# A change to a kernel

A Trainium2 kernel in raw Bass. Each change is traced through the code before it is run; then its result is given, and at the end why.

## The inputs

From the reference program:

~~~python
D_MODEL = 1024
BATCH = 1
SEQ = 128
DEPTH = 1
DEC_BATCH = 1
DEC_SEQ = 512
PAST_LEN = 256
GRID_W = 64
D_ATTN = D_MODEL // 2
HEAD_DIM = 64
N_HEADS_A = D_ATTN // HEAD_DIM
WIN_ROWS = 8
WIN_COLS = 16
D_POOL = D_MODEL // 4
POOL_WINDOWS = (2, 4, 8, 16)
POOL_GROUP_DIM = D_POOL // len(POOL_WINDOWS)
D_CONV = D_MODEL // 4
CONV_WIDTH = 31
D_MIX = D_ATTN + D_POOL + D_CONV
D_IN = 3 * D_ATTN + D_POOL + 2 * D_CONV
N_EXPERTS = 16
N_GROUPS = 4
EXPERTS_PER_GROUP = N_EXPERTS // N_GROUPS
TOP_K = 2
D_FF = 512
EPS = 1e-6
kernel_name = "hybrid_natten_pool_conformer_moe_diffusion_step"
_drawn_inputs = setup_inputs
def setup_inputs(seed: int = 0) -> dict:
    key = jax.random.key(seed)
    ks = jax.random.split(key, 32)
    def nrm(k, shape, s):
        return jax.random.normal(k, shape, jnp.float32) * s
    return {
        "x_prompt": nrm(ks[0], (BATCH, SEQ, D_MODEL), 1.0),
        "x_sample": nrm(ks[1], (DEC_BATCH, DEC_SEQ, D_MODEL), 1.0),
        "cache_k": nrm(ks[2], (DEC_BATCH, DEPTH, PAST_LEN, N_HEADS_A, HEAD_DIM), 1.0),
        "cache_v": nrm(ks[3], (DEC_BATCH, DEPTH, PAST_LEN, N_HEADS_A, HEAD_DIM), 1.0),
        "c": nrm(ks[4], (DEC_BATCH, D_MODEL), 1.0),
        "c_ctx": nrm(ks[5], (D_MODEL,), 1.0),
        "w_ada": nrm(ks[6], (DEPTH, D_MODEL, 6 * D_MODEL), 0.5 * D_MODEL ** -0.5),
        "b_ada": nrm(ks[7], (DEPTH, 6 * D_MODEL), 0.02),
        "norm1_g": 1.0 + nrm(ks[8], (DEPTH, D_MODEL), 0.1),
        "norm2_g": 1.0 + nrm(ks[9], (DEPTH, D_MODEL), 0.1),
        "w_in": nrm(ks[10], (DEPTH, D_MODEL, D_IN), D_MODEL ** -0.5),
        "w_out": nrm(ks[11], (DEPTH, D_MIX, D_MODEL), D_MIX ** -0.5),
        "rpb": nrm(ks[12], (DEPTH, N_HEADS_A, 2 * WIN_ROWS - 1, 2 * WIN_COLS - 1), 0.1),
        "pool_w": nrm(ks[13], (DEPTH, len(POOL_WINDOWS), POOL_GROUP_DIM, POOL_GROUP_DIM), POOL_GROUP_DIM ** -0.5),
        "pool_scale": 1.0 + nrm(ks[14], (DEPTH, D_POOL), 0.1),
        "conv_w": nrm(ks[15], (DEPTH, CONV_WIDTH, D_CONV), CONV_WIDTH ** -0.5),
        "conv_b": nrm(ks[16], (DEPTH, D_CONV), 0.02),
        "conv_ln_g": 1.0 + nrm(ks[17], (DEPTH, D_CONV), 0.1),
        "conv_ln_b": nrm(ks[18], (DEPTH, D_CONV), 0.02),
        "conv_pw_w": nrm(ks[19], (DEPTH, D_CONV, D_CONV), D_CONV ** -0.5),
        "conv_pw_b": nrm(ks[20], (DEPTH, D_CONV), 0.02),
        "w_router": nrm(ks[21], (D_MODEL, N_EXPERTS), D_MODEL ** -0.5),
        "b_router": nrm(ks[22], (N_EXPERTS,), 0.01),
        "moe_w_gate": nrm(ks[23], (DEPTH, N_EXPERTS, D_MODEL, D_FF), D_MODEL ** -0.5),
        "moe_w_up": nrm(ks[24], (DEPTH, N_EXPERTS, D_MODEL, D_FF), D_MODEL ** -0.5),
        "moe_w_down": nrm(ks[25], (DEPTH, N_EXPERTS, D_FF, D_MODEL), D_FF ** -0.5),
        "final_g": 1.0 + nrm(ks[26], (D_MODEL,), 0.1),
    }
def setup_inputs(seed=0):
    import zlib
    import numpy as np
    out = dict(_drawn_inputs(seed))
    spreads = {}
    factors = {'cache_k': 3.01,
     'rpb': 8.0,
     'pool_scale': 2.688,
     'conv_b': 6.061,
     'conv_ln_g': 2.879,
     'conv_ln_b': 6.258,
     'conv_pw_b': 8.0}
    for name, (base, spread) in spreads.items():
        noise = np.random.default_rng([zlib.crc32(name.encode()), seed]).standard_normal(out[name].shape)
        drawn = base * np.exp(spread * noise) if base else spread * noise
        out[name] = __import__('jax').numpy.asarray(drawn.astype(out[name].dtype))
    for name, factor in factors.items():
        out[name] = (out[name] * factor).astype(out[name].dtype)
    return out
~~~

## The kernel

This version passes the check below. Parts that the changes do not touch are left out, as marked.

~~~python
from contextlib import ExitStack
import numpy as np
import concourse.bass as bass
from concourse import mybir
from concourse.alu_op_type import AluOpType as ALU
ACT = mybir.ActivationFunctionType
F32 = mybir.dt.float32
U32 = mybir.dt.uint32
I32 = mybir.dt.int32
AX = mybir.AxisListType
P = 128
D = 1024
KD = D // P
NCTX = 128
NLAT = 512
NTOK = NLAT + NCTX
# ... lines 17 to 23 left out
NE, NG, EPG = 16, 4, 4
DFF = 512
FC = DFF // P
# ... lines 27 to 32 left out
LC = NLAT + 2 * HALO + NCTX + 2 * HALO
CTXP = NLAT + 2 * PADP
# ... lines 35 to 51 stand in the diff
CO, _o = {}, 0
for _n, _w in CW:
# ... lines 54 to 104 left out
def fill_plan(evacuation):
    plan = [(("vec",), "D")]
# ... lines 107 to 116 left out
    plan += [(("k", m), "A") for m in range(4)] + [(("kc",), "A"), (("adT", 6), "A"), (("ada", 7), "A")]
    plan += [(("mu",), "D"), (("muc",), "D")]
    plan += [(("v", m), "A") for m in range(2)] + [(("var",), "D"), (("varc",), "D")]
    plan += [(("v", m), "A") for m in range(2, 4)] + [(("vc",), "A"), (("adT", 7), "A"), (("ada", 8), "A")]
    plan += [(("ko",), "A"), (("pl", 0), "A"), (("pl", 1), "A"), (("plc",), "A"), (("adT", 8), "A")]
    for j in range(STEPS):
# ... lines 123 to 129 stand in the diff
    for i in range(1, TT + LAG):
        if 1 < i < TT:
            plan.append((("wo", i, 0), "D"))
        if i >= LAG:
            plan += [(("hT", i - LAG, 0), "A"), (("hT", i - LAG, 1), "A")]
        if i < TT:
            plan.append((("wo", i, 1), "D"))
        if i >= TT:
            plan += [(("lgT", i - TT), "A"), (("lg", i - TT), "A")]
    plan += [(("rank",), "D"), (("first",), "D"), (("table",), "D")]
    return plan
# ... lines 141 to 154 stand in the diff
ORDER = [("ada", 0), ("ada", 2), ("in", 3), ("ada", 1), ("ada", 3), ("in", 4), ("ada", 4), ("ada", 5), ("in", 0),
         ("ada", 6), ("in", 1), ("in", 2), ("ada", 7), ("ada", 8), ("ada", 9), ("ada", 10), ("ada", 11), ("out", 0),
         ("out", 1)]
SLOT = [0, 1, 2, 0, 1, 0, 1, 2, 1, 0, 2, 1, 0, 2, 1, 0, 2, 1, 0]
LOADS = [(key, key if key[0] == "ada" else LAST[key[1]] if key[0] == "in" else ("wo", TT - 1, 1)) for key in ORDER]
# ... lines 160 to 164 left out
def build(nc, t):
    ctx = ExitStack()
    def sb(name, shape, dt=F32):
        return ctx.enter_context(nc.sbuf_tensor(name, shape, dt))
    def sem(name):
        return ctx.enter_context(nc.semaphore(name))
    bank = [ctx.enter_context(nc.psum_tensor(f"bank{i}", [P, 512], F32)) for i in range(8)]
    slots = sb("slots", [P, 3, 4096])
    x = sb("x", [P, TT, D])
    ra = sb("ra", [P, KD * NTOK])
# ... lines 175 to 188 left out
    ridx = sb("ridx", [P, NT], U32)
# ... lines 190 to 199 left out
    ident = K("ident")
    hT = ra[:, :].rearrange("p (k n) -> p k n", k=KD)
    bc = ra[:, 0:4096].rearrange("p (b n) -> p b n", b=4)
    cuts, o = [], 0
# ... lines 204 to 211 left out
    at = cuts[7]
# ... lines 213 to 224 left out
    before = rb[:, 13568 + 10 * NT:13568 + 10 * NT + (TT + 1) * NE]
# ... lines 226 to 236 left out
    mrow = re[0:64, 5312:5440]
# ... lines 238 to 242 left out
    yo = re[:, 0:2048].rearrange("p (b n) -> p b n", b=2)
    gs = re[:, 2048:3072].rearrange("p (b n) -> p b n", b=2)
# ... lines 245 to 259 stand in the diff
    x_in = [sem(f"x_in{i}") for i in range(TT)]
    h2_out = [sem(f"h2_out{i}") for i in range(2)]
# ... lines 262 to 266 left out
        def link(ins):
            n[0] += 1
            ins.then_inc(S[name], 1)
            eng.wait_ge(S[name], n[0])
        return link
    def filled(eng, *key):
        eng.wait_ge(S["psum_full"], NTH[key] + 1)
        return bank[BANK[key]]
    def emptied(eng, *key):
        eng.wait_ge(S["evac_a" if WHO[key] == "A" else "evac_d"], TURN[key])
# ... lines 277 to 282 left out
    def ge(eng, s, n):
        if not (isinstance(n, int) and n <= 0):
            eng.wait_ge(S[s] if isinstance(s, str) else s, n)
# ... lines 286 to 299 left out
    def turn(i, b):
        return 2 * i + b if isinstance(i, int) else NE
# ... lines 302 to 315 left out
    def _(sp):
        sp.dma_start(cst[:, :], t["consts"]).then_inc(S["cst_in"], 16)
        for n, (key, _) in enumerate(LOADS):
# ... lines 319 to 323 left out
            if n == 6:
                sp.dma_start(pww[:, :, :], t["conv_pw_w"][0].rearrange("(k p) n -> p k n", p=P)).then_inc(S["small_in"], 16)
                sp.dma_start(wr, t["w_router"].rearrange("(k p) n -> p k n", p=P)).then_inc(S["small_in"], 16)
                sp.dma_start(br, t["b_router"].rearrange("(a n) -> a n", a=1).to_broadcast([P, NE])).then_inc(S["small_in"], 16)
# ... lines 328 to 331 left out
            if BEFORE[n] is not None:
                sp.wait_ge(S["psum_full"], NTH[LOADS[BEFORE[n]][1]] + 1)
            kind, j = key
            if kind == "ada":
                src = t["w_ada"][0].rearrange("(k p) n -> p k n", p=P)[:, :, 512 * j:512 * j + 512]
            elif kind == "in":
# ... lines 338 to 347 stand in the diff
                    sp.dma_start(rest, cuts[11][0:P - c, :].unsqueeze(1).to_broadcast([P - c, len(at_q), D])).then_inc(
                        S["zeros_out"], 16)
# ... lines 350 to 359 left out
        for q in range(3):
            sp.wait_ge(S["psum_full"], NTH[LOADS[NLOAD - 3 + q][1]] + 1)
# ... lines 362 to 366 left out
        def store(b, tile):
            sp.wait_ge(S["y_evac_a"], tile + 1)
            sp.wait_ge(S["y_evac_d"], tile + 1)
# ... lines 370 to 375 stand in the diff
                sp.dma_start(t["yd"][row:row + 64, 512 * h:512 * h + 512],
                             yo[64 * h:64 * h + 64, b, 0:512]).then_inc(y_out[b], 16)
            if cap(tile) == 96:
                for q in range(4):
                    sp.dma_start(t["yd"][row + 64:row + 96, 256 * q:256 * q + 256],
                                 yo[32 * q:32 * q + 32, b, 512:768]).then_inc(y_out[b], 16)
        for tile in range(NE - 2):
# ... lines 383 to 387 left out
            sp.wait_ge(S["gu_full"], tile * 2 + 1)
            load(b, 0, e)
            sp.wait_ge(S["gu_full"], tile * 2 + 2)
# ... lines 391 to 395 left out
        def load_more(b, tile, n):
            at_n = slice(n + 1, n + 2) if isinstance(n, int) else bass.ds(n + 1, 1)
            e = sp.value_load(oi[0:1, at_n], min_val=0, max_val=NE - 1)
            sp.wait_ge(S["gu_full"], tile * 2 + 1)
            load(b, 0, e)
            sp.wait_ge(S["gu_full"], tile * 2 + 2)
# ... lines 402 to 417 left out
        with sp.If(more > 2):
            with sp.Fori(1, MAXOV // 2) as i:
                over_pair(i)
# ... lines 421 to 426 stand in the diff
            if c < 4:
                sp.dma_start(tile_rows(t["y_sample"][0])[c], fy[:, c, 1, :]).then_inc(S["out_done"], 16)
# ... lines 429 to 432 left out
    def _(act):
        link = chained(act, "act_chain")
        sc = nc.scalar
        def evac(out, in_, func=ACT.Copy, last=True, **kw):
            ins = sc.activation(out, in_, func, **kw)
            if last:
                ins.then_inc(S["evac_a"], 1)
        o = 0
        for name, rows in VR:
# ... lines 442 to 444 left out
            act.dma_start(vrow[o:o + rows, :], src.rearrange("(a p) -> a p", p=P)).then_inc(S["vec_in"], 16)
# ... lines 446 to 449 left out
        sc.activation(cond[:, :, 1], V("c"), ACT.Silu).then_inc(S["cond_ready"], 1)
        def ada(j):
# ... lines 452 to 455 left out
        def adT(j):
# ... lines 457 to 466 left out
        sc.activation(ss[:, 1, :], ss[:, 0, :], ACT.Sqrt).then_inc(S["sqrt_ready"], 1)
# ... lines 468 to 511 left out
        def swish():
# ... lines 513 to 517 left out
            ins.then_inc(S["act_ready"], 1)
        emptied(act, "muc")
        sc.activation(sg[:, :, 0:NLAT], acc[:, :, 0:NLAT], ACT.Square)
        sc.activation(sg[:, :, NLAT:NTOK], acc[:, :, CTXC:CTXC + NCTX], ACT.Square).then_inc(S["sq_ready"], 1)
        for j in range(4):
            b = filled(act, "v", j)
            evac(vl[:, j, :, 0:DH], b[:, :].rearrange("p (h e) -> p h e", h=H))
            if j == 2:
                emptied(act, "varc")
                sc.activation(rs, rs, ACT.Sqrt).then_inc(S["sd_ready"], 1)
# ... lines 528 to 542 left out
        def pw(m):
            b = filled(act, "pw", m)
            evac(ungroup(mT[:, 6 + m, 0:NLAT]), group(b[:, :]), ACT.Identity, bias=V("conv_pw_b")[:, m:m + 1])
        def pwc():
# ... lines 547 to 550 left out
        def modT():
            b = filled(act, "modT")
            evac(mrow, b[0:64, 0:P])
        beside = {"pw": pw, "pwc": pwc, "ada": ada, "adT": adT, "modT": modT}
        def aT(i):
            b = filled(act, "aT", i)
            evac(mT[:, 0:4, i * P:(i + 1) * P], b[:, :].rearrange("p (m n) -> p m n", m=4))
        act.wait_ge(S["zeros_out"], 16 * 3)
        for j in range(STEPS):
# ... lines 560 to 563 left out
            for u in (2 * j, 2 * j + 1) if j < PAIRS else ():
                act.wait_ge(S["smax_done"], u + 1)
# ... lines 566 to 572 left out
        for j in range(2):
            emptied(act, "Sc", j)
            sc.activation(pr[:, j, :], pr[:, j, :], ACT.Exp).then_inc(S["expc_done"], 1)
        for j in range(2):
            act.wait_ge(S["pv_done"], PAIRS)
            b = filled(act, "PTc", j)
            evac(pts[:, j, :], b[:, :])
        def rms2(i):
# ... lines 581 to 583 left out
            sc.activation(junk2, x[:, i, :], ACT.Square, accum_out=ss[:, 0, i:i + 1]).then_inc(S["ssq2_ready"], 1)
            act.wait_ge(S["ms2_ready"], i + 1)
            sc.activation(ss[:, 1, i:i + 1], ss[:, 0, i:i + 1], ACT.Sqrt).then_inc(S["sqrt2_ready"], 1)
# ... lines 587 to 608 left out
        def xt_out(i, b):
            c = cap(turn(i, b))
            act.wait_ge(S["xt_full"], i * 4 + (2 * b + 1))
            ge(act, "gu_full", i * 4 + (2 * b - 2))
            sc.activation(xt[:, b, 0:4, 0:c], bank[0][:, :].rearrange("p (k n) -> p k n", k=4)[:, :, 0:c],
# ... lines 614 to 623 stand in the diff
            w = 128 if c == 64 else 256
            sc.activation(hidT[:, b, 0:w], bank[6][:, 0:w], ACT.Copy).then_inc(S["hidT_evac_a"], 1)
            act.wait_ge(S["y_full"], i * 4 + (2 * b + 1))
# ... lines 627 to 632 stand in the diff
        over_tiles(act, tiles)
        def gate(c):
            act.wait_ge(fy_in[c], 32)
            sc.activation(fy[:, c, 0, :], fy[:, c, 0, :], ACT.Copy, scale=wts[:, 0, c:c + 1]).then_inc(S["first_ready"], 1)
        gate(0)
        gate(1)
        for d in range(TT):
            act.wait_ge(S["x2_ready"], d + 1)
            sc.activation(fy[:, d, 1, :], x[:, d, :], ACT.Square, accum_out=ss[:, 0, d:d + 1]).then_inc(S["ssq3_ready"], 1)
# ... lines 642 to 644 left out
            sc.activation(ss[:, 1, d:d + 1], ss[:, 0, d:d + 1], ACT.Sqrt).then_inc(S["sqrt3_ready"], 1)
    @block.vector
    def _(dve):
        link = chained(dve, "dve_chain")
        v = nc.vector
        def evac(out, in_):
            v.tensor_copy(out, in_).then_inc(S["evac_d"], 1)
# ... lines 652 to 654 left out
        v.tensor_scalar(ss[:, 0, :], ss[:, 0, :], 1.0 / D, EPS, ALU.mult, ALU.add).then_inc(S["ms_ready"], 1)
# ... lines 656 to 691 left out
        for key, a, w in (("mu", 0, NLAT), ("muc", CTXC, NCTX)):
# ... lines 693 to 695 left out
            ins.then_inc(S["evac_d"], 1)
        for key, a, w in (("var", 0, NLAT), ("varc", NLAT, NCTX)):
            b = filled(dve, key)
            v.tensor_scalar(rs[:, a:a + w], b[:, 0:w], 1.0 / 256, EPS, ALU.mult, ALU.add).then_inc(S["evac_d"], 1)
# ... lines 700 to 705 left out
        def norm(u):
            dve.wait_ge(S["pv_done"], PAIRS + 4 * (u + 1))
# ... lines 708 to 710 left out
            v.tensor_tensor(at.rearrange("p (q j e) -> p j q e", q=4, j=2)[:, u], ob[:, :, 0:DH],
                            rw[:, 32 + 4 * u:36 + 4 * u].unsqueeze(2).to_broadcast([P, 4, DH]), ALU.mult).then_inc(S["o_free"], 1)
        def spread(tile):
            emptied(dve, "S", 8 * tile + 7)
            one = rw[:, 8 * tile:8 * tile + 8]
            link(v.reciprocal(one, st[:, 0, 8 * tile:8 * tile + 8]))
            if tile == 0:
                dve.wait_ge(S["kcache_out"], 16)
            else:
                filled(dve, "R", tile - 1)
            v.tensor_copy(at.rearrange("p (h e) -> p h e", h=H),
                          one.unsqueeze(2).to_broadcast([P, H, DH])).then_inc(S["spread_ready"], 1)
# ... lines 723 to 731 stand in the diff
            link(v.tensor_reduce(st[:, 0, 4 * j:4 * j + 4], four, AX.X, ALU.max))
            filled(dve, "PT", 2 * PAIRS - 4 + j)
            v.tensor_tensor(pr[:, j, :].rearrange("p (h n) -> p h n", h=4), four,
                            st[:, 0, 4 * j:4 * j + 4].unsqueeze(2).to_broadcast([P, 4, P]),
                            ALU.subtract).then_inc(S["evac_d"], 1)
        def add_mixed(i, hf):
            if (i, hf) == (0, 0):
                dve.wait_ge(S["bc_in"], 16 * 4)
# ... lines 740 to 742 left out
            v.tensor_tensor(x[:, i, cols], x[:, i, cols], b[:, :], ALU.add).then_inc(S["evac_d"], 1)
        beside = {"Sc": prompt_scores, "wo": add_mixed}
        for j in range(STEPS):
            for u in (2 * j, 2 * j + 1) if j < PAIRS else ():
                b = filled(dve, "S", u)
                link(v.tensor_reduce(st[:, 0, u:u + 1], b[:, 256:512], AX.X, ALU.max))
                dve.wait_ge(S["bm_ready"], u + 1)
                link(v.tensor_tensor_reduce(b[:, 0:256], b[:, 0:256], bm[:, u % 4, :], 1.0, st[:, 0, u:u + 1],
                                            ALU.add, ALU.max, st[:, 1, u:u + 1]))
                v.tensor_scalar(st[:, 2, u:u + 1], st[:, 1, u:u + 1], -1.0, None, ALU.mult).then_inc(S["smax_done"], 1)
# ... lines 753 to 759 left out
        for i in range(TT):
# ... lines 761 to 767 left out
            v.tensor_scalar(ss[:, 0, i:i + 1], ss[:, 0, i:i + 1], 1.0 / D, EPS, ALU.mult, ALU.add).then_inc(S["ms2_ready"], 1)
# ... lines 769 to 839 left out
        ex, rk, ofs, jt, row, til, ov, tt_, sl = (q10[:, q] for q in range(9))
# ... lines 841 to 845 left out
        rank, rows = cnt, misc[:, 0:NE]
        v.tensor_copy(rows, b[:, 2 * n:2 * n + NE])
        link(v.tensor_copy(rank, b[:, 0:n]))
        v.tensor_tensor(rank, rank, b[:, n:2 * n], ALU.add).then_inc(S["evac_d"], 1)
        emptied(dve, "rank")
        def rows_of(at_row):
            for k in range(2):
                v.tensor_tensor(rowhot[:, k * TT:(k + 1) * TT, :], K("iota").unsqueeze(1).to_broadcast([P, TT, P]),
                                at_row[:, k].unsqueeze(2).to_broadcast([P, TT, P]), ALU.is_equal).then_inc(S["rows_hot"], 1)
        pick(rk, three(rank))
        v.tensor_tensor(firsthot.rearrange("p (k i) e -> p k i e", k=2),
                        hot.rearrange("p k (i e) -> p k i e", i=TT)[:, :, :, 0:2],
                        K("tok").unsqueeze(1).unsqueeze(3).to_broadcast([P, 2, TT, 2]), ALU.mult).then_inc(S["tiles_hot"], 1)
        rows_of(rk)
        tab = room[:, 0:48].rearrange("p (t e) -> p t e", t=3)
        base, capy, off = tab[:, 0], tab[:, 1], tab[:, 2]
        key, excess, nov, upto, small = (room[:, o:o + NE] for o in (48, 64, 80, 96, 112))
        pairs = room[:, 128:128 + 196].rearrange("p (a b) -> p a b", a=14)
        order, late = base[:, 2:NE], small[:, 2:NE]
# ... lines 865 to 867 left out
        link(v.tensor_tensor(pairs, key[:, 2:NE].unsqueeze(1).to_broadcast([P, 14, 14]),
                             key[:, 2:NE].unsqueeze(2).to_broadcast([P, 14, 14]), ALU.is_gt))
        link(v.tensor_reduce(order, pairs, AX.X, ALU.add))
        b = filled(dve, "first")
        evac(ridx[:, 0:2], b[:, 0:2])
# ... lines 873 to 878 stand in the diff
        link(v.tensor_tensor(excess, rows, capy, ALU.subtract))
        over5 = room[:, 128:208].rearrange("p (e q) -> p e q", q=5)
        link(v.tensor_tensor(over5, excess.unsqueeze(2).to_broadcast([P, NE, 5]),
                             K("thr")[:, 0:5].unsqueeze(1).to_broadcast([P, NE, 5]), ALU.is_gt))
# ... lines 883 to 899 left out
        link(v.tensor_scalar(ov, ov, 0.0, None, ALU.is_ge))
        link(v.scalar_tensor_tensor(sl, jt, float(P), cp, ALU.mult, ALU.add))
        link(v.tensor_tensor(sl, sl, ov, ALU.mult))
        link(v.tensor_tensor(row, rk, sl, ALU.subtract))
        link(v.tensor_tensor(tt_, ofs, jt, ALU.add))
# ... lines 905 to 910 stand in the diff
        link(v.tensor_tensor(th, K("iota")[:, 0:NT].unsqueeze(1).unsqueeze(1).to_broadcast([P, 2, TT, NT]),
                             til.unsqueeze(3).to_broadcast([P, 2, TT, NT]), ALU.is_equal))
        v.tensor_tensor(th, th, K("tok").unsqueeze(1).unsqueeze(3).to_broadcast([P, 2, TT, NT]),
                        ALU.mult).then_inc(S["tiles_hot"], 1)
        rows_of(row)
# ... lines 916 to 931 left out
        v.tensor_copy(oi[:, 0:1 + MAXOV + 14], names).then_inc(S["oi_ready"], 1)
# ... lines 933 to 942 left out
        def xt_out(i, b):
# ... lines 944 to 946 left out
            v.tensor_copy(xt[:, b, 4:8, 0:c],
                          bank[1][:, :].rearrange("p (k n) -> p k n", k=4)[:, :, 0:c]).then_inc(S["xt_evac_d"], 1)
        def tiles(i, b):
            c = cap(turn(i, b))
            dve.wait_ge(S["silu_done"], i * 2 + (b + 1))
            dve.wait_ge(S["gu_full"], i * 4 + (2 * b + 2))
            ge(dve, "hidT_full", i * 4 + (2 * b - 2))
# ... lines 954 to 963 stand in the diff
            a, w = (256, 256) if c == 64 else (512, 256 if c == 96 else 512)
            v.tensor_copy(yo[:, b, a:a + w], bank[5][:, 0:w]).then_inc(S["y_evac_d"], 1)
        over_tiles(dve, tiles)
        def mean_square(c):
            dve.wait_ge(S["ssq3_ready"], c + 1)
            v.tensor_scalar(ss[:, 0, c:c + 1], ss[:, 0, c:c + 1], 1.0 / D, EPS, ALU.mult, ALU.add).then_inc(S["ms3_ready"], 1)
# ... lines 970 to 993 left out
    def _(pool):
        link = chained(pool, "pool_chain")
# ... lines 996 to 1000 left out
        for name, rows in VR2:
# ... lines 1002 to 1005 left out
            pool.dma_start(cwrow[o:o + rows, :], src.rearrange("(a p) -> a p", p=P)).then_inc(S["cw_in"], 16)
# ... lines 1007 to 1009 left out
        g.memset(cuts[11], 0.0).then_inc(S["zeros_ready"], 1)
# ... lines 1011 to 1018 left out
        def modulation(vec, a=0, n=KD):
# ... lines 1020 to 1029 left out
        pool.wait_ge(S["evac_d"], 1)
# ... lines 1031 to 1040 left out
        pool.dma_start(flat[0:8].unsqueeze(0), cuts[11][0:1, 0:8]).then_inc(S["rwin_out"], 16)
        pool.dma_start(flat[8 + 16384:24576].rearrange("(a b) -> a b", a=8), cuts[11][0:8, 0:1023]).then_inc(S["rwin_out"], 16)
# ... lines 1043 to 1075 left out
        pool.dma_start(t["new_v"][0, 0], vp[:, :, 0:DH]).then_inc(S["vcache_out"], 16)
        emptied(pool, "ko")
        pool.dma_start(t["new_k"][0, 0].rearrange("n h e -> n (h e)"), at).then_inc(S["kcache_out"], 16)
        def row(vec, who):
            r = (2 * vec + who) * KD
            return t["modr"][r:r + KD, :].rearrange("a b -> (a b)").unsqueeze(0).to_broadcast([P, D])
        pool.wait_ge(S["raw_in"], 16 * 16)
        for s in range(2 * PAIRS):
            if s >= 4:
                pool.wait_ge(S["smax_done"], s - 3)
            tile, h = s // H, s % H
            var = (0, 1, 1, 2)[tile]
            g.tensor_tensor(bm[:, s % 4, :].rearrange("p (g c r) -> p g c r", g=4, r=8),
                            raw[:, h, :, :].rearrange("p r (g c) -> p g c r", g=4),
                            K("mask")[:, 256 * var:256 * var + 256].rearrange("p (g c r) -> p g c r", g=4, r=8),
# ... lines 1091 to 1105 stand in the diff
        for i in range(TT):
            if i < TT - 1:
                pool.wait_ge(S["hn_ready"], i + 1)
                g.tensor_tensor(h2[:, i % 2, :], h2[:, i % 2, :], bc[:, 3, :], ALU.add).then_inc(S["h2_ready"], 1)
# ... lines 1110 to 1112 left out
            pool.dma_start(t["h2d"][i * P:(i + 1) * P, :], h2[:, i % 2, :]).then_inc(h2_out[i % 2], 16)
        for q, src in enumerate((row(3, 1), row(3, 0), t["final_g"].rearrange("(a n) -> a n", a=1).to_broadcast([P, D]))):
            pool.dma_start(bc[:, q, :], src).then_inc(S["bcend_in"], 16)
# ... lines 1116 to 1118 left out
        def gather(b, tile):
# ... lines 1120 to 1122 left out
            g.tensor_copy(gi[:, b:b + 1], ridx[:, at_n]).then_inc(S["gi_ready"], 1)
            pool.wait_ge(S["gi_ready"], tile + 1)
            pool.sem_inc(S["gi_seen"], 1)
            g.indirect_dma_start(xg[0:c, b, :], None, t["h2d"],
                                 bass.IndirectOffsetOnAxis(ap=gi[0:c, b:b + 1], axis=0)).then_inc(xg_in[b], 16)
        gather(0, 0)
        gather(1, 1)
        emptied(pool, "table")
# ... lines 1131 to 1136 stand in the diff
            pool.sem_inc(S["xg_seen"], 1)
        over_tiles(pool, tiles, overflow)
# ... lines 1139 to 1141 left out
        for c in range(TT):
            for k in range(2):
                g.indirect_dma_start(fy[:, c, k, :], None, t["yd"],
                                     bass.IndirectOffsetOnAxis(ap=slot_u[:, k, c:c + 1], axis=0)).then_inc(fy_in[c], 16)
        pool.wait_ge(S["vcache_out"], 16)
    @block.tensor
# ... lines 1148 to 1159 stand in the diff
        def slot(*key):
            n = LOADNO[key]
# ... lines 1162 to 1172 left out
        def ada(j):
# ... lines 1174 to 1185 left out
        def adT(j):
# ... lines 1187 to 1280 left out
        def pw(m):
            pe.wait_ge(S["act_ready"], 1)
# ... lines 1283 to 1286 left out
        def pwc():
# ... lines 1288 to 1293 left out
        def modT():
# ... lines 1295 to 1297 left out
        def prompt_scores(j):
            b = take("Sc", j)
            for q in range(4):
                p = slice(64 * j, 64 * j + 64)
                ins = mm(b[:, q * P:(q + 1) * P], qT[p, q, NLAT:NTOK], kpT[p, q, :], start=True, stop=True)
            give(ins)
        wo = []
        def project_out(i, hf):
# ... lines 1306 to 1312 stand in the diff
                         start=k == 0, stop=k == KD - 1)
            give(ins)
        beside = {"pw": pw, "pwc": pwc, "ada": ada, "adT": adT, "modT": modT, "Sc": prompt_scores, "wo": project_out}
        def aT(i):
            pe.wait_ge(S["o_free"], 2)
            transposes(("aT", i), [at[:, m * P:(m + 1) * P] for m in range(4)])
        def score(pair):
            tile, m = pair // 4, pair % 4
            rows = [slice(64 * u, 64 * u + 64) for u in range(2)]
            b = [take("S", 2 * pair + u) for u in range(2)]
            for u, p in enumerate(rows):
                mm(b[u][:, 0:256], qT[p, m, tile * P:(tile + 1) * P], kT[p, m, tile * P:tile * P + 256],
                   start=True, stop=True)
            for u, p in enumerate(rows):
                give(mm(b[u][:, 256:512], qT[p, m, tile * P:(tile + 1) * P], kcT[p, m, :],
# ... lines 1328 to 1335 stand in the diff
                for u in range(2):
                    h = 2 * m + u
                    v = (vl[:, tile, h, 0:DH], vl[:, (tile + 1) % 4, h, 0:DH], vc[:, 0, h, 0:DH], vc[:, 1, h, 0:DH])[q]
                    ins = mm(bank[6 + tile % 2][64 * u:64 * u + 64, m * P:(m + 1) * P], v, pts[:, u, q * P:(q + 1) * P],
                             start=q == 0, stop=q == 3)
            ins.then_inc(S["pv_done"], 1)
        emptied(pe, "k", 3)
        pe.wait_ge(S["cachev_in"], 32)
# ... lines 1344 to 1358 stand in the diff
            transposes(("PTc", j), [pr[:, j, q * P:(q + 1) * P] for q in range(4)])
# ... lines 1360 to 1366 stand in the diff
                   start=True, stop=True).then_inc(S["pv_done"], 1)
        project_out(1, 0)
        aT(4)
# ... lines 1370 to 1440 left out
        def gate_up_rows(q, w, rows):
            for k in range(KD):
                ins = mm(bank[2 + q][:, :], rows[:, k, :], w[:, k, :], start=k == 0, stop=k == KD - 1)
            return ins
# ... lines 1445 to 1463 left out
        def down_halves(to, wd, ht, a, w):
            for n, f in enumerate((0, 2, 1, 3)):
                for h in range(2):
                    o = f % 2 * P + f // 2 * 64
                    ins = mm(to[64 * h:64 * h + 64, 0:w], ht[:, o:o + 64], wd[:, f, 512 * h + a:512 * h + a + w],
                             start=n == 0, stop=n == FC - 1)
            return ins
        def down_quarters(to, wd, ht):
            for f in range(FC):
                for h in range(4):
# ... lines 1474 to 1490 stand in the diff
                w = weights(i, b, 1)
                gate_up_quarters(1, w, rows)
                gate_up_halves(1, w, rows).then_inc(S["gu_full"], 1)
            else:
                gate_up_halves(0, w, rows).then_inc(S["gu_full"], 1)
                w = weights(i, b, 1)
# ... lines 1497 to 1509 stand in the diff
            if turn(i, b) == 0:
                emptied(pe, "table")
            ht = hidT[:, b, :]
            ge(pe, "y_evac_a", i * 2 + b)
            ge(pe, "y_evac_d", i * 2 + b)
# ... lines 1515 to 1520 stand in the diff
                pe.wait_ge(S["hidT_evac_d"], i * 2 + (b + 1))
                down_quarters(bank[5], wd, ht).then_inc(S["y_full"], 1)
            else:
                pe.wait_ge(S["hidT_evac_d"], i * 2 + (b + 1))
                down_halves(bank[4], wd, ht, 0, 256).then_inc(S["y_full"], 1)
                down_halves(bank[5], wd, ht, 256, 256).then_inc(S["y_full"], 1)
        for hf in range(2):
# ... lines 1528 to 1554 left out
~~~

## The check

Each version is built for the chip and then run in the instruction-level simulator with its race detector on. The run must end, and the outputs must be finite and agree with the reference within bounds. A version can fail by a data race, a semaphore race, a deadlock, NaN or inf, wrong values, a read of memory that it has not written, or a refusal by the build. The simulator fills memory that was never written with NaN and refuses most reads of bytes that still belong to an earlier tile.

## Change 1, to the kernel above

~~~diff
--- before.py
+++ after.py
@@ -35,17 +35,21 @@
 CTXC = NLAT + 2 * HALO
 NACC = LC - 2 * HALO
 CAP = [P] * 6 + [96] * 6 + [64] * 4
+EXTRA = 32
+WIDE = 2
 VISIT = [0, 1, 12, 2, 6, 7, 13, 3, 8, 9, 14, 4, 10, 11, 5, 15]
 def most_overflow():
     left, n = 2 * NTOK, 0
-    for least in [c + 1 for c in sorted(CAP)] + [P] * (2 * NTOK // P):
+    for least in sorted(c + 1 + EXTRA * (p == WIDE) for p, c in enumerate(CAP)) + [P] * (2 * NTOK // P):
         if left < least:
             return n
         left, n = left - least, n + 1
 MAXOV = most_overflow()
 MAXOV += MAXOV % 2
 NT = NE + MAXOV + 2
-BIG = NE + MAXOV
+MORE = NE + MAXOV
+BIG = MORE + 1
+WTILE = VISIT.index(WIDE)
 RING = 6
 CW = [("ident", P), ("tri", P), ("ones", P), ("iota", P), ("tok", TT), ("tie", 16),
       ("edge", 32), ("invw", 2), ("cols2", 2), ("mask", 3 * 256), ("thr", 8), ("fold", 16)]
@@ -123,7 +127,7 @@
         scores = [(("S", 2 * j + u), "A") for u in range(2) if j < PAIRS]
         turned = [(("PT", 2 * j - 2 + u), "A") for u in range(2) if 1 <= j < PAIRS + 1]
         others = [(key, "D" if key[0] in ("Sc", "wo") else "A") for key in BESIDE.get(j, ())]
-        plan += turned + scores + others if evacuation else scores + others + turned
+        plan += turned + scores + others if evacuation or j >= PAIRS else scores + turned + others
         if j >= 5 and j % 4 == 1:
             plan.append((("R", j // 4 - 1), "D"))
     plan += [(("PTc", 0), "A"), (("PTc", 1), "A"), (("wo", 0, 1), "D"), (("wo", 1, 0), "D"), (("aT", 4), "A")]
@@ -141,14 +145,19 @@
 LAG = 2
 PAIRS = 2 * H
 STEPS = PAIRS + 3
-BESIDE = {0: [("pw", 0)], 1: [("pw", 1)], 2: [("pwc",), ("ada", 9)], 4: [("adT", 9), ("ada", 10)],
-          6: [("adT", 10), ("ada", 11)], 8: [("adT", 11)], 13: [("modT",)], PAIRS + 1: [("Sc", 0), ("Sc", 1)],
-          PAIRS + 2: [("wo", 0, 0)]}
+BESIDE = {0: [("pw", 0)], 1: [("pw", 1)], 2: [("pwc",)], 3: [("ada", 9)], 4: [("adT", 9)], 7: [("ada", 10)],
+          8: [("adT", 10)], 11: [("ada", 11)], 12: [("adT", 11)], 15: [("modT",)],
+          PAIRS + 1: [("Sc", 0), ("Sc", 1)], PAIRS + 2: [("wo", 0, 0)]}
 PLAN = fill_plan(False)
 TAKEN = fill_plan(True)
 NTH = {key: n for n, (key, _) in enumerate(PLAN)}
 ASIDE = {("table",): 5, ("ada", 1): 6, ("adT", 1): 7, ("ada", 3): 6, ("adT", 3): 7}
+ASIDE.update({("S", u): u % 4 for u in range(2 * PAIRS)})
+ASIDE.update({("PT", u): 4 + u % 2 for u in range(2 * PAIRS)})
+ASIDE.update({key: 6 + (j + 1) // 4 % 2 if j > 2 else 7 for j in BESIDE if j < PAIRS for key in BESIDE[j]})
+ASIDE.update({("R", t): 6 + (t + 1) % 2 for t in range(4)})
 BANK = {key: ASIDE.get(key, n % RING) for key, n in NTH.items()}
+PRIOR = {key: next((k for k, _ in reversed(PLAN[:n]) if BANK[k] == BANK[key]), None) for key, n in NTH.items()}
 WHO = {key: who for key, who in PLAN}
 TURN = {key: sum(1 for k, w in TAKEN[:n + 1] if w == who) for n, (key, who) in enumerate(TAKEN)}
 LAST = {3: ("pac",), 4: ("gc",), 0: ("qc",), 1: ("kc",), 2: ("vc",)}
@@ -245,15 +254,19 @@
     hidT = re[:, 3072:4096].rearrange("p (b n) -> p b n", b=2)
     wset = [[slots[:, s, :] for s in EVEN], [odd[:, q, :] for q in range(3)]]
     fy = slots[:, :, :].rearrange("p a b -> p (a b)")[:, 0:2 * TT * D].rearrange("p (c k n) -> p c k n", c=TT, k=2)
+    xg2 = ra[0:EXTRA, 3072:4096]
+    xt2 = ra[:, 4096:4352].rearrange("p (k n) -> p k n", k=KD)
+    gs2, hid2, hidT2, yo2 = ra[:, 4352:4480], ra[:, 4480:4608], ra[:, 4608:4736], ra[:, 4736:4992]
     pa_, pb_ = ra[:, 4096:4416], ra[:, 4416:4736]
     rw = re[:, 5120:5440]
     S = {n: sem(n) for n in """cst_in vec_in cw_in small_in poolw_in cachek_in cachev_in rpb_in rpad_out rwin_out raw_in bc_in bc2_in
         psum_full evac_a evac_d cond_zero cond_ready ssq_ready ms_ready sqrt_ready xn_ready mod_ready h_ready h0_ready
         pads_ready rpad_ready ones_ready tap_done df_ready sq_ready sd_ready yn_ready
-        act_ready bm_ready smax_done pv_done spread_ready o_free expc_done mrow_out kcache_out vcache_out
+        act_ready bm_ready smax_done pv_done spread_ready mixed_ready o_free expc_done mrow_out kcache_out vcache_out
         ssq2_ready ms2_ready sqrt2_ready hn_ready h2_ready h2_last tiles_hot rows_hot route_ready ridx_ready oi_ready
         xt_full xt_evac_a xt_evac_d gu_full silu_done hid_done hidT_full hidT_evac_a hidT_evac_d y_full y_evac_a y_evac_d bcend_in
         first_ready x2_ready ssq3_ready ms3_ready sqrt3_ready rms3_ready out_ready out_done
+        more_in more_xt more_xt_evac more_silu more_hid more_hidT_evac more_y more_y_evac more_out
         zeros_ready zeros_out moe_stored over_stored gi_seen xg_seen gi_ready dve_chain pool_chain act_chain""".split()}
     w_slot = [sem(f"w_slot{i}") for i in range(3)]
     w_odd = [sem(f"w_odd{i}") for i in range(3)]
@@ -338,10 +351,10 @@
                 src = t["w_in"][0].rearrange("(k p) n -> p k n", p=P)[:, :, 512 * j:min(512 * j + 512, 2304)]
             else:
                 src = t["w_out"][0].rearrange("(k p) n -> p k n", p=P)[:, 4 * j:4 * j + 4, :]
-            if n == 12:
+            if n == 15:
                 sp.wait_ge(S["zeros_ready"], 1)
                 sp.dma_start(t["yd"][NE * P:BIG * P, :].rearrange("(q p) n -> p q n", p=P),
-                             cuts[11].unsqueeze(1).to_broadcast([P, MAXOV, D])).then_inc(S["zeros_out"], 16)
+                             cuts[11].unsqueeze(1).to_broadcast([P, MAXOV + 1, D])).then_inc(S["zeros_out"], 16)
                 for c in (96, 64):
                     at_q = [q for q in range(NE) if CAP[q] == c]
                     rest = t["yd"][at_q[0] * P:(at_q[-1] + 1) * P, :].rearrange("(q p) n -> p q n", p=P)[c:P]
@@ -370,6 +383,11 @@
             if not isinstance(tile, int) or cap(tile) == P:
                 row = place(tile) * P if isinstance(tile, int) else tile * P
                 sp.dma_start(t["yd"][bass.ds(row, P), :], yo[:, b, :]).then_inc(y_out[b], 16)
+                if isinstance(tile, int) and tile == WTILE:
+                    sp.wait_ge(S["more_y_evac"], 1)
+                    for q in range(4):
+                        sp.dma_start(t["yd"][MORE * P:MORE * P + EXTRA, 256 * q:256 * q + 256],
+                                     yo2[32 * q:32 * q + 32, :]).then_inc(S["more_out"], 16)
                 return
             row = place(tile) * P
             for h in range(2):
@@ -421,6 +439,7 @@
                 sp.nop()
         for b in range(2):
             sp.wait_ge(y_out[b], stored(b, NE))
+        sp.wait_ge(S["more_out"], 64)
         sp.sem_inc(S["moe_stored"], 1)
         for c in range(TT):
             sp.wait_ge(S["out_ready"], c + 1)
@@ -614,10 +633,16 @@
                           ACT.Copy).then_inc(S["xt_evac_a"], 1)
         def tiles(i, b):
             c = cap(turn(i, b))
+            wide = turn(i, b) == WTILE
+            if wide:
+                act.wait_ge(S["more_xt"], 1)
+                sc.activation(xt2, bank[0][:, 0:256].rearrange("p (k n) -> p k n", k=KD), ACT.Copy).then_inc(S["more_xt_evac"], 1)
             act.wait_ge(S["gu_full"], i * 4 + (2 * b + 1))
             ge(act, "hid_done", i * 4 + (2 * b - 2))
             w = 512 if c == P else 4 * c
             sc.activation(gs[:, b, 0:w], bank[2][:, 0:w], ACT.Silu).then_inc(S["silu_done"], 1)
+            if wide:
+                sc.activation(gs2, bank[0][:, 0:P], ACT.Silu).then_inc(S["more_silu"], 1)
             xt_out(i + b, 1 - b)
             act.wait_ge(S["hidT_full"], i * 4 + (2 * b + 1))
             ge(act, "y_full", i * 4 + (2 * b - 2))
@@ -627,6 +652,9 @@
             ge(act, y_out[b], y_stored(i, b))
             w = 256 if c == 64 else 512
             sc.activation(yo[:, b, 0:w], bank[4][:, 0:w], ACT.Copy).then_inc(S["y_evac_a"], 1)
+            if wide:
+                act.wait_ge(S["more_y"], 1)
+                sc.activation(yo2, bank[6][:, 0:256], ACT.Copy).then_inc(S["more_y_evac"], 1)
         xt_out(0, 0)
         act.wait_ge(S["xt_full"], 2)
         sc.activation(xt[:, 0, 4:8, :], bank[1][:, :].rearrange("p (k n) -> p k n", k=4), ACT.Copy).then_inc(S["xt_evac_d"], 1)
@@ -723,9 +751,10 @@
         def weigh(tile):
             dve.wait_ge(S["pv_done"], 4 * tile + 4)
             b = filled(dve, "R", tile)
-            link(v.tensor_copy(at, b[:, :]))
+            evac(at, b[:, :])
+            emptied(dve, "R", tile)
             v.tensor_tensor(mT[:, 0:4, tile * P:(tile + 1) * P], bank[6 + tile % 2][:, :].rearrange("p (m n) -> p m n", m=4),
-                            at.rearrange("p (m n) -> p m n", m=4), ALU.mult).then_inc(S["evac_d"], 1)
+                            at.rearrange("p (m n) -> p m n", m=4), ALU.mult).then_inc(S["mixed_ready"], 1)
         def prompt_scores(j):
             b = filled(dve, "Sc", j)
             four = b[:, :].rearrange("p (h n) -> p h n", h=4)
@@ -873,6 +902,8 @@
         link(v.tensor_scalar(late, order, 4.0, -32.0, ALU.is_ge, ALU.mult))
         link(v.tensor_scalar(capy[:, 2:NE], order, 10.0, -32.0, ALU.is_ge, ALU.mult))
         link(v.tensor_tensor(capy[:, 2:NE], capy[:, 2:NE], late, ALU.add))
+        link(v.tensor_scalar(late, order, 1.0, float(EXTRA), ALU.is_lt, ALU.mult))
+        link(v.tensor_tensor(capy[:, 2:NE], capy[:, 2:NE], late, ALU.add))
         link(v.memset(capy[:, 0:2], 0.0))
         link(v.tensor_scalar(capy, capy, float(P), None, ALU.add))
         link(v.tensor_scalar(order, order, 2.0, None, ALU.add))
@@ -905,6 +936,10 @@
         link(v.scalar_tensor_tensor(tt_, tt_, float(NE), bs, ALU.add, ALU.subtract))
         link(v.tensor_tensor(tt_, tt_, ov, ALU.mult))
         link(v.tensor_tensor(til, bs, tt_, ALU.add))
+        link(v.tensor_scalar(ov, ov, -1.0, 1.0, ALU.mult, ALU.add))
+        link(v.scalar_tensor_tensor(ov, rk, float(P), ov, ALU.is_ge, ALU.mult))
+        link(v.scalar_tensor_tensor(row, ov, -float(P), row, ALU.mult, ALU.add))
+        link(v.scalar_tensor_tensor(til, ov, float(MORE - WIDE), til, ALU.mult, ALU.add))
         link(v.scalar_tensor_tensor(sl, til, float(P), row, ALU.mult, ALU.add))
         link(v.tensor_copy(slot_u[:, :, :], sl))
         th = tilehot.rearrange("p (k c) n -> p k c n", k=2)
@@ -954,10 +989,15 @@
             for cols in {P: (slice(0, 256), slice(256, 512)), 96: (slice(0, 256), slice(256, 384)),
                          64: (slice(0, 128), slice(128, 256))}[c]:
                 v.tensor_tensor(hid[:, b, cols], gs[:, b, cols], bank[3][:, cols], ALU.mult).then_inc(S["hid_done"], 1)
+            if turn(i, b) == WTILE:
+                dve.wait_ge(S["more_silu"], 1)
+                v.tensor_tensor(hid2, gs2, bank[1][:, 0:P], ALU.mult).then_inc(S["more_hid"], 1)
             dve.wait_ge(S["hidT_full"], i * 4 + (2 * b + 2))
             ge(dve, "y_full", i * 4 + (2 * b - 2))
             a, w = {P: (256, 256), 96: (256, 128), 64: (128, 128)}[c]
             v.tensor_copy(hidT[:, b, a:a + w], bank[7][:, 0:w]).then_inc(S["hidT_evac_d"], 1)
+            if turn(i, b) == WTILE:
+                v.tensor_copy(hidT2, bank[7][:, 256:384]).then_inc(S["more_hidT_evac"], 1)
             xt_out(i + b, 1 - b)
             dve.wait_ge(S["y_full"], i * 4 + (2 * b + 2))
             ge(dve, y_out[b], y_stored(i, b))
@@ -1091,15 +1131,13 @@
                             ALU.add).then_inc(S["bm_ready"], 1)
             if s == 11:
                 modulation(4)
-            if s == 21:
+            if s == 27:
                 modulation(5)
-            if s == 27:
-                emptied(pool, "modT")
-                pool.dma_start(t["modr"], mrow).then_inc(S["mrow_out"], 16)
-            if s == 30:
-                pool.wait_ge(S["mrow_out"], 16)
-                for q, (vec, who) in enumerate(((0, 1), (0, 0), (2, 1), (1, 1))):
-                    pool.dma_start(bc[:, q, :], row(vec, who)).then_inc(S["bc_in"], 16)
+        emptied(pool, "modT")
+        pool.dma_start(t["modr"], mrow).then_inc(S["mrow_out"], 16)
+        pool.wait_ge(S["mrow_out"], 16)
+        for q, (vec, who) in enumerate(((0, 1), (0, 0), (2, 1), (1, 1))):
+            pool.dma_start(bc[:, q, :], row(vec, who)).then_inc(S["bc_in"], 16)
         emptied(pool, "aT", 4)
         for q, vec in enumerate((2, 1)):
             pool.dma_start(bc2[:, q, :], row(vec, 0)).then_inc(S["bc2_in"], 16)
@@ -1131,6 +1169,9 @@
         def tiles(i, b):
             pool.wait_ge(S["xt_full"], i * 4 + (2 * b + 2))
             gather(b, i * 2 + (2 + b))
+            if turn(i, b) == WTILE - 2:
+                g.indirect_dma_start(xg2, None, t["h2d"],
+                                     bass.IndirectOffsetOnAxis(ap=ridx[0:EXTRA, MORE:MORE + 1], axis=0)).then_inc(S["more_in"], 16)
         def overflow(i, b):
             tiles(i, b)
             pool.wait_ge(xg_in[b], i * 16 + 32)
@@ -1148,12 +1189,8 @@
     def _(pe):
         mm = nc.tensor.matmul
         def take(*key):
-            n = NTH[key]
-            if key in ASIDE:
-                if key in (("ada", 3), ("adT", 3)):
-                    emptied(pe, key[0], 1)
-            elif n >= RING:
-                emptied(pe, *PLAN[n - RING][0])
+            if PRIOR[key] is not None:
+                emptied(pe, *PRIOR[key])
             return bank[BANK[key]]
         def give(ins):
             ins.then_inc(S["psum_full"], 1)
@@ -1306,7 +1343,10 @@
             if not wo:
                 wo.extend(slot("out", j).rearrange("p (k n) -> p k n", k=4) for j in range(2))
             if hf == 0:
-                emptied(pe, "aT" if i == 4 else "R", i)
+                if i < 4:
+                    pe.wait_ge(S["mixed_ready"], i + 1)
+                else:
+                    emptied(pe, "aT", 4)
             b = take("wo", i, hf)
             for k in range(KD):
                 ins = mm(b[:, :], mT[:, k, i * P:(i + 1) * P], wo[k // 4][:, k % 4, 512 * hf:512 * hf + 512],
@@ -1328,8 +1368,8 @@
                         start=True, stop=True))
         def values(pair):
             tile, m = pair // 4, pair % 4
-            if m == 0 and tile >= 2:
-                emptied(pe, "R", tile - 2)
+            if m == 0 and tile >= 1:
+                emptied(pe, "R", tile - 1)
             for u in range(2):
                 emptied(pe, "PT", 2 * pair + u)
             for q in range(4):
@@ -1344,15 +1384,21 @@
         for j in range(STEPS):
             if j < PAIRS:
                 score(j)
-            for key in BESIDE.get(j, ()):
-                beside[key[0]](*key[1:])
+            else:
+                for key in BESIDE.get(j, ()):
+                    beside[key[0]](*key[1:])
             if 2 <= j < PAIRS + 2:
                 values(j - 2)
             for s in (2 * j - 2, 2 * j - 1) if 1 <= j < PAIRS + 1 else ():
                 emptied(pe, "S", s)
                 transposes(("PT", s), [pr[:, s % 4, q * P:(q + 1) * P] for q in range(4)])
+            if j < PAIRS:
+                for key in BESIDE.get(j, ()):
+                    ge(pe, "mixed_ready", (j - 3) // 4)
+                    beside[key[0]](*key[1:])
             if j >= 5 and j % 4 == 1:
                 pe.wait_ge(S["spread_ready"], j // 4)
+                ge(pe, "mixed_ready", j // 4 - 1)
                 transposes(("R", j // 4 - 1), [at[:, m * P:(m + 1) * P] for m in range(4)])
         for j in range(2):
             pe.wait_ge(S["expc_done"], j + 1)
@@ -1360,7 +1406,10 @@
         project_out(0, 1)
         for j in range(2):
             emptied(pe, "PTc", j)
-            emptied(pe, "R", 2 + j)
+            if j == 0:
+                emptied(pe, "R", 3)
+            else:
+                pe.wait_ge(S["mixed_ready"], 4)
             ob = bank[6 + j]
             for q in range(4):
                 mm(ob[:, 65 * q:65 * q + 65], pts[:, j, q * P:(q + 1) * P], vp[:, 2 * q + j, :],
@@ -1474,17 +1523,43 @@
                     ins = mm(to[32 * h:32 * h + 32, 0:256], ht[:, 256 + 32 * f:288 + 32 * f], wd[:, f, 256 * h:256 * h + 256],
                              start=f == 0, stop=f == FC - 1)
             return ins
+        def gate_up_more(q, w):
+            for k in range(KD):
+                for h in range(4):
+                    ins = mm(bank[q][32 * h:32 * h + 32, 0:P], xt2[:, k, :], w[:, k, P * h:P * h + P],
+                             start=k == 0, stop=k == KD - 1)
+            return ins
+        def down_more(wd):
+            for f in range(FC):
+                for h in range(4):
+                    ins = mm(bank[6][32 * h:32 * h + 32, 0:256], hidT2[:, 32 * f:32 * f + 32], wd[:, f, 256 * h:256 * h + 256],
+                             start=f == 0, stop=f == FC - 1)
+            return ins
         def tiles(i, b):
             c = cap(turn(i, b))
+            wide = turn(i, b) == WTILE
             rows = xt[:, b, :, :]
             w = weights(i, b, 0)
             pe.wait_ge(S["xt_evac_a"], i * 2 + (b + 1))
             pe.wait_ge(S["xt_evac_d"], i * 2 + (b + 1))
+            if wide:
+                pe.wait_ge(S["more_in"], 16)
+                for q in range(KD):
+                    ins = nc.tensor.transpose(bank[0][:, EXTRA * q:EXTRA * q + EXTRA], xg2[:, q:D:KD],
+                                              ident[0:EXTRA, 0:EXTRA])
+                ins.then_inc(S["more_xt"], 1)
             ge(pe, "hid_done", i * 4 + 2 * b)
             if c == P:
-                gate_up_rows(0, w, rows).then_inc(S["gu_full"], 1)
+                ins = gate_up_rows(0, w, rows)
+                if wide:
+                    pe.wait_ge(S["more_xt_evac"], 1)
+                    ins = gate_up_more(0, w)
+                ins.then_inc(S["gu_full"], 1)
                 w = weights(i, b, 1)
-                gate_up_rows(1, w, rows).then_inc(S["gu_full"], 1)
+                ins = gate_up_rows(1, w, rows)
+                if wide:
+                    ins = gate_up_more(1, w)
+                ins.then_inc(S["gu_full"], 1)
             elif c == 96:
                 gate_up_halves(0, w, rows)
                 gate_up_quarters(0, w, rows).then_inc(S["gu_full"], 1)
@@ -1497,13 +1572,20 @@
                 gate_up_halves(1, w, rows).then_inc(S["gu_full"], 1)
             if turn(i, b) == 0:
                 table()
+            if wide:
+                pe.wait_ge(S["more_silu"], 1)
             xT(i + b, 1 - b, 0)
+            if turn(i, b) == WTILE + 1:
+                pe.wait_ge(S["more_y_evac"], 1)
             ge(pe, "hidT_evac_a", i * 2 + b)
             ge(pe, "hidT_evac_d", i * 2 + b)
             for hf in range(2):
                 pe.wait_ge(S["hid_done"], i * 4 + (2 * b + hf + 1))
                 for n, f in enumerate({P: ((0, 1), (2, 3)), 96: ((0, 1), (2,)), 64: ((0,), (1,))}[c][hf]):
                     ins = nc.tensor.transpose(bank[6 + hf][:, n * P:(n + 1) * P], hid[:, b, f * P:(f + 1) * P], ident)
+                if wide and hf == 1:
+                    pe.wait_ge(S["more_hid"], 1)
+                    ins = nc.tensor.transpose(bank[7][:, 256:384], hid2, ident)
                 ins.then_inc(S["hidT_full"], 1)
             xT(i + b, 1 - b, 1)
             wd = weights(i, b, 2)
@@ -1515,6 +1597,9 @@
             pe.wait_ge(S["hidT_evac_a"], i * 2 + (b + 1))
             if c == P:
                 down_rows(0, wd, ht, lambda: pe.wait_ge(S["hidT_evac_d"], i * 2 + (b + 1))).then_inc(S["y_full"], 1)
+                if wide:
+                    pe.wait_ge(S["more_hidT_evac"], 1)
+                    down_more(wd).then_inc(S["more_y"], 1)
                 down_rows(1, wd, ht, None).then_inc(S["y_full"], 1)
             elif c == 96:
                 down_halves(bank[4], wd, ht, 0, 512).then_inc(S["y_full"], 1)
~~~

### Trace

1. The diff, hunk by hunk.
 - Constants: `EXTRA = 32`, `WIDE = 2`, `MORE`, `BIG = MORE + 1`, `WTILE`, and the `most_overflow` list.
 - Plan: order of turned, scores and others. `BESIDE`: the same keys at new steps. `ASIDE` puts S in banks 0-3, PT in 4-5, beside work and R in 6-7. `PRIOR` is new.
 - Buffers `xg2, xt2, gs2, hid2, hidT2, yo2` in `ra`; ten semaphores (`mixed_ready` and nine `more_*`).
 - SP: zeros move from load 12 to 15 and grow by a tile; the extra store; a final wait on `more_out`.
 - ACT and DVE: extra evacuations in the wide tile. `weigh` splits its increment. Routing: capacity plus 32, and the `row`/`til` correction.
 - Pool: modulation points, `mrow` and `bc` DMAs after the loop, an extra gather.
 - PE: `take` by `PRIOR`, waits on `mixed_ready`, `gate_up_more`, `down_more`.

2. Constants. `CAP[2]` is 128, so the sorted list is 65 x4, 97 x6, 129 x5, 161. From 1280: 260 and 582 leave 438; three 129s leave 51. n = 13, so `MAXOV` = 14, as before. `NT` = 32, `MORE` = 30, `BIG` = 31. Column 31 of `ridx[:, NT]` exists. `VISIT.index(2)` = 3, so `WTILE` = 3, i=1, b=1, with capacity 128. The allocation of `yd` and the other uses of `BIG` are left out.

3. Does PE's give order match `PLAN`? For j<16 PE runs `score`, `values`, PT transposes, beside, R; `PLAN` has scores, turned, others, R. At j=16 only PT; at 17 Sc then R3; at 18 wo. They match. The set of keys is unchanged, so later indices and banks n%6 keep their values.

4. Can beside work or R overwrite live values in banks 6 and 7? Values of tile t sit in 6+t%2.
 - j=3,4: beside bank 7, values tile 0 in 6. R0 (j=5) in 7, whose `PRIOR` is adT 9.
 - j=6: values tile 1 in bank 7, after `emptied(pe, "R", tile - 1)`, which is R0.
 - j=7,8: beside bank 6, holding tile 0; `ge(pe, "mixed_ready", (j - 3) // 4)` gives 1. R1 (j=9) in 6, wait 1.
 - j=11,12: bank 7, wait 2. R2 (j=13) in 7, wait 2. j=15: modT in 6, wait 3. R3 (j=17) in 6, wait 3; tile 3 values are in 7.
 - Afterwards `ob` in bank 6 waits R3 and in bank 7 waits `mixed_ready` 4.
 Each reuse is ordered, and DVE reads the other bank while PE writes.

5. In `weigh`, is `at` read too early by the multiply? The Trainium skill says of VectorE that a same-engine read after write needs a semaphore. `emptied(dve, "R", tile)` waits for that copy's own `evac_d` count, and the multiply now raises `mixed_ready`, not `evac_d`. One increment per R remains, so `TURN` stays right.

6. Could the tighter waits deadlock? PE at step 6 issues `score(6)` before `values(4)` waits on R0. The DVE lines that call `weigh` are left out; the plan entry puts R at step 5. ACT's PT evacuation at step j presumably needs the previous pair's values, which PE issues before that transpose. S(2j) needs S(2j-4), two steps back. No cycle shows.

7. Pool. `modulation(4)` at s=11 presumably needs adT 9, evacuated in step 4, which needs biases only to 9. `modulation(5)` at s=27 presumably needs adT 11, step 12, biases only to 25. modT at step 15 comes after both. The loop then ends on smax 28, and `mrow` waits `emptied(pool, "modT")`. `bc` still signals 64 to `add_mixed`. Closed.

8. Zeros at load 15. Load 15 goes to slot 0, last used by load 12, ("ada", 7), so SP's wait is on an early key. ACT waits `zeros_out` at 48 before the step loop, and nothing SP needs before load 15 lies past that. The owner of `cuts[11]` is left out; the ACT wait is before its loop in both versions.

9. Routing. `late` becomes 32 where `order` < 1 and is added to capacity: 160 for place 2. For such a token of rank 128 to 159, `ov` is 0, then 1-0 times (rk>=128) is 1; `row` drops by 128, `til` becomes 2+28 = 30 = `MORE`. Experts 0 and 1 overflow at 128, so `ov` is 1 and the correction is 0. All instructions are linked. `slot_u` is 3840 + row, and SP stores `MORE * P` to `+EXTRA`, the same rows.

10. Gather. `xg2` is `ra` columns 3072:4096, which is `bc[3]` on 32 partitions. Its printed reader is Pool's h2 add, finished before h2d is stored; the later `bc` loads fill q = 0 to 2 only. The gather is issued at turn 1, after `emptied(pool, "table")`, and PE waits `more_in` 16 at turn 3. Unfilled rows presumably read index 0, harmless.

11. Wide tile, bank 0: PE waits both `xt_evac` counts, transposes eight blocks of 32 columns, and raises `more_xt`. ACT copies to `xt2`; PE waits `more_xt_evac` before `gate_up_more(0)` overwrites the bank. ACT takes Silu after `gu_full` 7, which follows that last matmul, and `more_silu` is waited before `xT(..., 0)`. Bank 1: DVE multiplies after `gu_full` 8; PE waits `more_hid` before `xT(..., 1)`. Only one DVE input is PSUM. Four-way outputs lie at partitions 32h, separate quadrants, so interleaved starts do not clear each other, as the Trainium skill measures the zero region.

12. Banks 7 and 6. `hid2` transposes into columns 256:384, beside 0:256. DVE raises `hidT_evac_d` before reading that extra part, so could the next tile overwrite bank 7? PE waits `more_hidT_evac` before `down_more`, earlier than the next tile. Bank 6 is free after `hidT_evac_a`; ACT reads it after `more_y`, and turn 4 waits `more_y_evac` before its transposes. PE needs nothing else from ACT in between, so no cycle.

13. Layouts. `hidT2[:, 32f:32f+32]` is the f block with 32 tokens, against `wd[:, f, 256h:...]`; `yo2` row group q holds columns 256q. These agree. `xg2[:, q:D:KD]` needs weights split as (p k); those loads and `xT` are left out.

14. Do the weights live long enough? `gate_up_more` precedes each `gu_full` increment, and `down_more` precedes the second `y_full`. SP's `more_out` reaches 4 x 16 = 64 before `moe_stored`. Dynamic overflow tiles have turn `NE`, never 3 or 4.

15. Space in `ra`: columns 4096 to 4992 of 5120, used only at turn 3. `pa_`/`pb_` overlap them, but no printed line of the MoE phase uses them; omitted users remain a risk.

16. No fault follows from the printed lines. The riskiest new access is DVE's late read of bank 7 in `hidT2`, closed by `pe.wait_ge(S["more_hidT_evac"], 1)`; the bank 6/7 rotation is closed by `mixed_ready`. The forecast is a pass, with residual risk in omitted aliases and in `BIG`.

Verdict before the run: it passes the check (chance of passing: 76 in 100).

### Result

The version passed the check. It also gave the right result on a Trainium2 chip.

## Why change 1 passed

A near version failed with a data race:

~~~text
PsumBankConflict: PSUM bank conflict (core 0): Activation READ(bank7) and the earlier PE WRITE(bank7) both use PSUM bank 7, partitions 0-31, and nothing orders them: the earlier instruction is PE instruction #859 and engine Activation is only synchronized with PE instructions through #850.
Prior Instruction I-4173 :  PE Matmult out=[dt.float32@bank7_set+256:[[512, 64], [1, 128]]] in=[dt.float32@rb_set+16184:[[16984, 128], [1, 128]], dt.float32@rb_set+9516:[[16984, 128], [1, 64]]] start_tensor_calc=False stop_tensor_calc=False tile_size=(128, 64) tile_position=(0, 0) 
[cut]
~~~

From that version to this one:

~~~diff
--- before.py
+++ after.py
@@ -155,5 +155,5 @@
 ASIDE.update({("S", u): u % 4 for u in range(2 * PAIRS)})
 ASIDE.update({("PT", u): 4 + u % 2 for u in range(2 * PAIRS)})
-ASIDE.update({key: 6 + (j + 5) // 4 % 2 if j > 4 else 7 for j in BESIDE if j < PAIRS for key in BESIDE[j]})
+ASIDE.update({key: 6 + (j + 1) // 4 % 2 if j > 2 else 7 for j in BESIDE if j < PAIRS for key in BESIDE[j]})
 ASIDE.update({("R", t): 6 + (t + 1) % 2 for t in range(4)})
 BANK = {key: ASIDE.get(key, n % RING) for key, n in NTH.items()}
~~~

It holds because beside work takes the bank that `values` is not filling. `values` writes tile t to `bank[6 + tile % 2]`, for steps 4t+2 to 4t+5. With `6 + (j + 1) // 4 % 2 if j > 2 else 7`, steps 7 and 8 give bank 6 while tile 1 fills bank 7; steps 11 and 12 give 7 against tile 2 in 6; step 15 gives 6 against tile 3 in 7. `ge(pe, "mixed_ready", (j - 3) // 4)` then lets the older tile's product finish.

The near version's `(j + 5) // 4 % 2` gives 7 at steps 7 and 8 and 6 at 11 and 12: the bank being filled. Its message shows a 64-partition write at `bank7_set+256`, which fits m = 2 of tile 1, `values(6)` in step 8. The ACT read is likely the evacuation of `("ada", 10)`, given in step 7. `values` waits on an R only at m = 0 and on PT, not on that evacuation, so nothing orders the two. `mixed_ready` 1 at step 7 speaks for tile 0 only.

The rule is in the message and on the PSUM skill page: two engines may not use one bank and quadrant at once. The page gives an error and wrong data on silicon; no run of the near version on a chip is shown.

The trace in hindsight. The forecast was right. Step 4 decided it: its bank list for steps 3 to 17 recounts correctly. Step 16 is false in "the bank 6/7 rotation is closed by `mixed_ready`": the shown edit to the near version leaves that wait as it is, yet it failed; the `(j + 1)` bank choice is needed too. Step 12 is false in "PE needs nothing else from ACT in between": turn 4 also waits `xt_evac_a` at 5, but ACT raises that before it waits on `more_y`, so there is still no cycle. Steps 2, 6, 7, 8, 10, 13 and 15 leaned on left-out lines or a presumption; the pass settles their doubts about `yd`, deadlock, layouts and aliases for the simulator, and the chip run gave right results.

To carry over. When side work shares two PSUM banks with an accumulator that alternates between them, tabulate for each step the bank being filled and the bank the side work takes. A wait on the previous tile's product does not protect the tile now being filled.
